# A change to a kernel

A Trainium2 kernel in raw Bass. Each change is traced through the code before it is run; then its result is given, and at the end why.

## The inputs

From the reference program:

~~~python
D_MODEL = 1024
BATCH = 1
SEQ = 1024
DEPTH = 2
DEC_BATCH = 8
DEC_SEQ = 8
PAST_LEN = 1024
PAGE_SIZE = 128
N_MIXERS = 2
N_A_LAYERS = (DEPTH + 1) // 2
N_B_LAYERS = DEPTH // 2
P_DIM = 256
EPS = 1e-6
ROPE_THETA = 10000.0
CHUNK = 128
A_WIDTH = 2 * D_MODEL
A_GROUPS = 8
A_GROUP_DIM = A_WIDTH // A_GROUPS
N_HEADS = 8
HEAD_DIM = D_MODEL // N_HEADS
N_KV_HEADS = 2
B_WIDTH = N_HEADS * HEAD_DIM
KV_WIDTH = N_KV_HEADS * HEAD_DIM
IDX_HEADS = 8
IDX_DIM = 64
TOPK_MAX = 256
Q_BLOCK = 128
B_SPLITS = (B_WIDTH, KV_WIDTH, KV_WIDTH, IDX_HEADS * IDX_DIM, IDX_DIM, IDX_HEADS, B_WIDTH)
B_IN = sum(B_SPLITS)
kernel_name = 'hybrid_gmlp_dsa_decode_step'
_drawn_inputs = setup_inputs
def setup_inputs(seed: int = 0) -> dict:
    key = jax.random.key(seed)
    ks = jax.random.split(key, 24)
    n_pages = PAST_LEN // PAGE_SIZE
    n_pool = (DEC_BATCH * n_pages * 5) // 4
    nrm = lambda k, shape, scale=1.0: jax.random.normal(k, shape, jnp.float32) * scale
    page_table = jax.random.permutation(ks[5], n_pool)[:DEC_BATCH * n_pages].reshape(DEC_BATCH, n_pages).astype(jnp.int32)
    return {
        'x_prompt': nrm(ks[0], (BATCH, SEQ, D_MODEL)),
        'x_sample': nrm(ks[1], (DEC_BATCH, DEC_SEQ, D_MODEL)),
        'cache_k': nrm(ks[2], (n_pool, N_B_LAYERS, PAGE_SIZE, N_KV_HEADS, HEAD_DIM)),
        'cache_v': nrm(ks[3], (n_pool, N_B_LAYERS, PAGE_SIZE, N_KV_HEADS, HEAD_DIM)),
        'cache_ik': nrm(ks[4], (n_pool, N_B_LAYERS, PAGE_SIZE, IDX_DIM)),
        'page_table': page_table,
        'p_prompt': nrm(ks[6], (DEPTH, BATCH, SEQ, P_DIM)),
        'p_sample': nrm(ks[7], (DEPTH, DEC_BATCH, DEC_SEQ, P_DIM)),
        'g_norm': 1.0 + nrm(ks[8], (DEPTH, D_MODEL), 0.05),
        'w_in_a': nrm(ks[9], (N_A_LAYERS, D_MODEL, 3 * A_WIDTH), D_MODEL ** -0.5),
        'w_s_a': nrm(ks[10], (N_A_LAYERS, A_GROUPS, CHUNK, CHUNK), CHUNK ** -0.5),
        'b_s_a': 1.0 + nrm(ks[11], (N_A_LAYERS, A_GROUPS, CHUNK), 0.1),
        'g_v_a': 1.0 + nrm(ks[12], (N_A_LAYERS, A_WIDTH), 0.05),
        'w_out_a': nrm(ks[13], (N_A_LAYERS, A_WIDTH, D_MODEL), A_WIDTH ** -0.5),
        'w_in_b': nrm(ks[14], (N_B_LAYERS, D_MODEL, B_IN), D_MODEL ** -0.5),
        'g_q_b': 1.0 + nrm(ks[15], (N_B_LAYERS, HEAD_DIM), 0.05),
        'g_k_b': 1.0 + nrm(ks[16], (N_B_LAYERS, HEAD_DIM), 0.05),
        'g_ik_b': 1.0 + nrm(ks[17], (N_B_LAYERS, IDX_DIM), 0.05),
        'w_out_b': nrm(ks[18], (N_B_LAYERS, B_WIDTH, D_MODEL), B_WIDTH ** -0.5),
        'g_pe': 1.0 + nrm(ks[19], (DEPTH, D_MODEL), 0.05),
        'w_pe_gate': nrm(ks[20], (DEPTH, D_MODEL, D_MODEL), D_MODEL ** -0.5),
        'w_pe_proj': nrm(ks[21], (DEPTH, P_DIM, D_MODEL), P_DIM ** -0.5),
    }
def setup_inputs(seed=0):
    import zlib
    import numpy as np
    out = dict(_drawn_inputs(seed))
    spreads = {}
    factors = {'g_q_b': 8.0, 'g_pe': 5.063}
    for name, (base, spread) in spreads.items():
        noise = np.random.default_rng([zlib.crc32(name.encode()), seed]).standard_normal(out[name].shape)
        drawn = base * np.exp(spread * noise) if base else spread * noise
        out[name] = __import__('jax').numpy.asarray(drawn.astype(out[name].dtype))
    for name, factor in factors.items():
        out[name] = (out[name] * factor).astype(out[name].dtype)
    return out
~~~

## The kernel

This version passes the check below. Parts that the changes do not touch are left out, as marked.

~~~python
from contextlib import ExitStack
import numpy as np
import concourse.bass as bass
from concourse import mybir
F32 = mybir.dt.float32
F32R = mybir.dt.float32r
BF16 = mybir.dt.bfloat16
I32 = mybir.dt.int32
U32 = mybir.dt.uint32
ALU = mybir.AluOpType
ACT = mybir.ActivationFunctionType
AX = mybir.AxisListType
P = 128
D = 1024
KD = D // P
SEQ, DEC_B, DEC_T = 1024, 8, 8
NS = DEC_B * DEC_T
NT = NS + SEQ
TP = NT + 4
NC3 = TP // 3
CHUNK = 128
NBLK = SEQ // CHUNK
# ... lines 23 to 30 left out
NH, DH, NKV, REP = 8, 128, 2, 4
IH, ID = 8, 64
# ... lines 33 to 37 left out
BANK = 512
GROUPS = [(0, 576, 4, True), (576, 516, 4, False)]
# ... lines 40 to 57 left out
        self.sems, self.before = sems, before
    def __getitem__(self, name):
        return self.sems[name]
    def at(self, name, value):
        return self.before[name] + value
class Tally:
    def __init__(self, eng, sem):
        self.eng, self.sem, self.n, self.i, self.per = eng, sem, 0, 0, 0
    def link(self, instruction):
        instruction.then_inc(self.sem, 1)
        self.n += 1
        self.eng.wait_ge(self.sem, self.i * self.per + self.n)
    def enter(self, i, per):
        self.i, self.per, self.at = i, per, self.n
    def leave(self, trips):
        assert self.n - self.at == self.per, (self.n - self.at, self.per)
        self.n = self.at + self.per * trips
        self.i = self.per = 0
def hybrid_trunk(nc, x_prompt, x_sample, cache_k, cache_v, cache_ik, page_table, p_prompt, p_sample,
# ... lines 77 to 81 left out
    with ctx:
        def sem(name):
            return ctx.enter_context(nc.semaphore(name))
        at = [(nc.sbuf_base + 63) // 64 * 64]
# ... lines 86 to 99 left out
        ident = fixed("ident", [P, P])
# ... lines 101 to 113 left out
        rbc = fixed("rbc", [P, TP])
# ... lines 115 to 118 left out
        D0, END = at[0], nc.sbuf_usable_end
# ... lines 120 to 147 left out
        H1 = D0 + 2 * KD * TP * 4
# ... lines 149 to 162 left out
        qT = pl("qT", [P, NH, TP])
        sc = pl("sc", [P, block_off(NBLK)])
        scs = pl("scs", [NS, SLS])
        swp = pl("swp", [P, TP])
        tq = pl("tq", [P, TP])
        sqt = pl("sqt", [P, TP])
# ... lines 169 to 176 left out
        pl = region(H1, H1 + NH * TP * 4)
        iqT = pl("iqT", [P, IH // 2, TP])
        csI, snI = pl("csI", [P, TP]), pl("snI", [P, TP])
        ikT = pl("ikT", [P, TP])
        iwT = nc.alloc_sbuf_tensor_at("iwT", [IH, TP], F32, offset=H1 + NH * TP * 4)
        pl = region(X0, X0 + KD * TP * 4)
# ... lines 183 to 189 left out
        pl = region(X0, X0 + KD * TP * 4)
        kT = pl("kT", [P, NKV, TP])
        vtok = pl("vtok", [P, 9, NKV * DH])
        csQ, snQ = pl("csQ", [P, TP]), pl("snQ", [P, TP])
        qb = pl("qb", [P, DEC_B, NKV, NS])
        kout = nc.alloc_sbuf_tensor_at("kout", [P, 9, NKV * DH], F32, offset=H1 + (IH // 2) * TP * 4)
        pl = region(D0, H1)
# ... lines 197 to 200 left out
        Ps = pl("Ps", [NS, SLS])
        PsT = pl("PsT", [P, 9, NS])
        amx, anb, asm, ars = (pl(n, [P, NBLK * NH]) for n in ("amx", "anb", "asm", "ars"))
        smx, snb, ssm, srs, qcol, nqcol = (pl(n, [NS, DEC_B]) for n in ("smx", "snb", "ssm", "srs", "qcol", "nqcol"))
        d8 = pl("d8", [NS, DEC_T])
# ... lines 206 to 213 stand in the diff
        def slot3(s):
            return PS[:, 3 * s:3 * s + 3, 0:NC3]
        def as3(ap):
            return ap.rearrange("p (b n) -> p b n", b=3)
        w_raw = [sem("w_raw0"), sem("w_raw1")]
        w_hi, w_lo = sem("w_hi"), sem("w_lo")
        w_used = sem("w_used")
        cst, cst_dma = sem("cst"), sem("cst_dma")
        dv, av, gv_ = sem("dv"), sem("av"), sem("gp_own")
        x_in = [sem(f"x_in{s}") for s in range(3)]
        x_tr, x_sq, x_ev, x_eva, x_dg = (sem(n) for n in ("x_tr", "x_sq", "x_ev", "x_eva", "x_dg"))
        ws_in, ws_tr, ws_ev, bd_in, gvb_in = (sem(n) for n in
                                                     ("ws_in", "ws_tr", "ws_ev", "bd_in", "gvb_in"))
        norm = {n: sem(f"norm_{n}") for n in ("sum", "rt", "hf", "hi", "lo")}
        turns = [Turn(norm, {n: (0, 2, 4, 7, 10)[t] if n in ("sum", "rt") else KD * t for n in norm})
                 for t in range(5)]
        nA, nG, nB = turns[0:2], [turns[2], turns[4]], turns[3]
        gmlp = {n: sem(f"A_{n}") for n in ("vev", "vtr", "vst", "vsq", "rv", "vs", "mix", "mt", "sz", "ut",
                                           "y", "yhi", "ylo", "xup")}
        sA = [Turn(gmlp, {n: g * {"vsq": 5, "rv": 1, "xup": KD}.get(n, KA) for n in gmlp}) for g in range(2)]
        vo_ok, vo_st = sem("vo_ok"), sem("vo_st")
        embed_sems = {n: sem(f"G_{n}") for n in ("pin", "pein", "ptr", "phi", "plo", "wph", "wpl", "pe", "sig",
# ... lines 236 to 238 left out
        stat = sem("stat")
        xs_out, xs_in, tabI, tabQ, pt_in = (sem(n) for n in ("xs_out", "xs_in", "tabI", "tabQ", "pt_in"))
        iq = {n: sem(f"iq_{n}") for n in ("swa", "t1d", "add")}
        qq = {n: sem(f"qq_{n}") for n in ("swa", "t1d", "add", "st", "end", "rt")}
        kk_ = {n: sem(f"k_{n}") for n in ("swa", "t1d", "sum", "rt", "done", "vev", "st")}
        tt_tr, tt_ev = sem("tt_tr"), sem("tt_ev")
        iw_tr, iw_ev = sem("iw_tr"), sem("iw_ev")
        sc_mm, sc_re, sc_ad, sc_ok = sem("sc_mm"), sem("sc_re"), sem("sc_ad"), sem("sc_ok")
# ... lines 247 to 253 stand in the diff
        kvp = [sem("kvp0"), sem("kvp1")]
        oy = {n: sem(f"oy_{n}") for n in ("y", "hi", "lo", "xup")}
        oy_turn = Turn(oy, {"lo": 0})
        xs = nc.dram_tensor("xs", [P, KD * TP], F32).ap()
        zs = nc.dram_tensor("zs", [KD, P, TP], F32).ap()
        tab = {n: nc.inline_tensor(a, name=n).ap() for n, a in
               zip(("tcI", "tsI", "tcQ", "tsQ"), rope_tables(ID // 2, 2) + rope_tables(DH // 2, 1))}
        STEPS = [(b, h) for b in range(NBLK) for h in range(NH)]
        PIECES = [(n, b, h, m) for n, (b, h) in enumerate(STEPS) for m in range((b + 4) // 4)]
        FIRST = [next(i for i, x in enumerate(PIECES) if x[0] == n) for n in range(len(STEPS))] + [len(PIECES)]
        SCORES = [(b, c, h) for b in range(2, NBLK) for c in range((b + 4) // 4) for h in range(IH)]
        y_tr, y_ev = sem("y_tr"), sem("y_ev")
        y_st = [sem("y_st0"), sem("y_st1")]
# ... lines 267 to 286 left out
        def norm_pe(pe, s, cols):
            for c, (a, n) in enumerate(cols):
                if c >= 2:
                    pe.wait_ge(s["rt"], s.at("rt", c - 1))
                nc.tensor.matmul(PS[:, 6 + c % 2, 0:n], ones[:], acc[:, a:a + n],
                                 start=True, stop=True).then_inc(s["sum"], 1)
        def norm_act(act, s, cols, hi):
            for c, (a, n) in enumerate(cols):
                act.wait_ge(s["sum"], s.at("sum", c + 1))
                nc.scalar.activation(rbc[:, a:a + n], PS[:, 6 + c % 2, 0:n], ACT.Sqrt,
                                     bias=eps[:], scale=1.0 / D).then_inc(s["rt"], 1)
# ... lines 298 to 301 left out
        def norm_dve(dve, own, s, cols, g, hf, hi, lo):
            a, n = cols[0][0], sum(c[1] for c in cols)
            dve.wait_ge(s["rt"], s.at("rt", len(cols)))
            own.link(nc.vector.reciprocal(rbc[:, a:a + n], rbc[:, a:a + n]))
            for k in range(KD + 1):
                if k < KD:
                    if k >= 2:
                        dve.wait_ge(s["lo"], s.at("lo", k - 1))
                    nc.vector.scalar_tensor_tensor(hf(k), xT[:, k, a:a + n], g(k), rbc[:, a:a + n],
                                                   ALU.mult, ALU.mult).then_inc(s["hf"], 1)
# ... lines 312 to 316 left out
        def group_cols(g):
            c0, n, _, _ = GROUPS[g]
# ... lines 319 to 321 left out
        def _(sp):
# ... lines 323 to 351 left out
            def gate_loads(layer):
# ... lines 353 to 355 left out
                sp.wait_ge(nG[layer]["sum"], nG[layer].at("sum", 3))
# ... lines 357 to 366 left out
            sp.wait_ge(nB["sum"], nB.at("sum", 3))
# ... lines 368 to 371 left out
            sp.wait_ge(nB["hf"], nB.at("hf", KD))
# ... lines 373 to 377 left out
            for b in range(DEC_B):
                if b >= 2:
                    sp.wait_ge(ss_["tr"], b - 1)
# ... lines 381 to 400 left out
            for base, off in ((U_Q, 0), (U_Z, ZOFF)):
                with sp.Fori(1 if base == U_Q else 0, NH // 2) as i:
                    for ff in range(2):
                        unit((base + ff) % 2, base + 2 * i + ff, pair(w_in_b[0], off, i, ff))
            for ff in range(2):
# ... lines 406 to 411 stand in the diff
                    page = sp.value_load(ptab[0:1, b * NPAGE + g:b * NPAGE + g + 1],
                                         min_val=0, max_val=cache_k.shape[0] - 1)
                    for dst, src in ((kpg, cache_k), (vpg, cache_v)):
                        sp.dma_start(dst[b % 2][:, g, :],
# ... lines 416 to 427 stand in the diff
            gate_loads(1)
            sp.wait_ge(kk_["st"], 16 * 6)
        @block.gpsimd
        def _(pool):
            own = Tally(pool, gv_)
# ... lines 433 to 435 left out
            nc.gpsimd.memset(xT[:, :, NT:TP], 0.0).then_inc(cst, 1)
            nc.gpsimd.memset(ss[:], 1.0).then_inc(cst, 1)
            nc.gpsimd.memset(sv[:], 1.0).then_inc(cst, 1)
            own.link(nc.gpsimd.memset(ident[:], 0.0))
            nc.gpsimd.affine_select(out=ident[:], in_=ident[:], compare_op=ALU.not_equal, fill=1.0, base=0,
# ... lines 441 to 467 left out
            for g in range(2):
                c0, n, _, _ = GROUPS[g]
# ... lines 470 to 473 left out
                pool.wait_ge(nA[g]["sum"], nA[g].at("sum", 2))
# ... lines 475 to 485 left out
            def gate_pool(layer, last):
                s, base = sG[layer], U_GATE[layer]
                pool.wait_ge(nG[layer]["sum"], nG[layer].at("sum", 3))
                own.link(nc.gpsimd.memset(acc[:], 0.0))
                nc.gpsimd.memset(pThi[:, :, NT:TP].bitcast(F32), 0.0).then_inc(s["plo"], 1)
                nc.gpsimd.memset(pTlo[:, :, NT:TP].bitcast(F32), 0.0).then_inc(s["plo"], 1)
# ... lines 492 to 504 left out
                else:
# ... lines 506 to 509 left out
                    own.leave(KD // 2)
# ... lines 511 to 519 left out
            nc.gpsimd.memset(iqb[:], 0.0).then_inc(ss_["pre"], 1)
            nscore = 0
            for b in range(2, NBLK):
                nscore += IH * ((b + 4) // 4)
                pool.wait_ge(sc_ad, nscore)
                d = slice(block_off(b) + b * P, block_off(b) + (b + 1) * P)
# ... lines 526 to 532 left out
                                    in_=new.rearrange("p (b t) -> p b t", t=DEC_T), compare_op=ALU.is_ge,
                                    fill=MASKED, base=DEC_T - 1, pattern=[[DEC_T, DEC_B], [0, DEC_T]],
                                    channel_multiplier=-1).then_inc(ss_["ok"], 1)
            for u in range(U_K + 1, U_Q + 1):
                split_lo(pool, u % 2, u)
            for base in (U_Q, U_Z):
# ... lines 539 to 545 stand in the diff
                for ff in range(2):
                    split_lo(pool, (U_O + ff + 1) % 2, U_O + 2 * i + ff + 1)
                    pool.wait_ge(oy["xup"], 2 * i + ff + 3)
                    add_squares(sqt[:], bass.ds(2 * i + ff, 1), 0, TP)
            own.leave(KD // 2)
            pool.sem_inc(stat, 1)
            gate_pool(1, True)
        @block.scalar
        def _(act):
# ... lines 555 to 560 left out
            act.sem_inc(z_ev, 2)
            act.wait_ge(cst, 7)
            for j in range(9):
# ... lines 564 to 570 left out
                nc.scalar.activation(xT[:, 4:8, c0:c0 + n],
                                     PSF[:, (2 * (j % 3) + 1) * BANK:(2 * (j % 3) + 2) * BANK]
# ... lines 573 to 578 left out
            for g in range(2):
# ... lines 580 to 600 left out
                nc.scalar.activation(rv[:], sv[:], ACT.Sqrt, bias=eps[:], scale=1.0 / AW).then_inc(s["rv"], 1)
# ... lines 602 to 661 left out
            with act.Fori(0, IH // 4) as i:
                for ff in range(2):
# ... lines 664 to 668 left out
                    swap(swp, ff, ID // 2, None).then_inc(iq["swa"], 1)
# ... lines 670 to 672 left out
            nc.scalar.activation(as3(sqt[0:ID, :]), slot3(0)[0:ID], ACT.Square).then_inc(kk_["swa"], 1)
# ... lines 674 to 679 left out
            def roots(n, dim):
                for c, (a, m) in enumerate(ALL_COLS):
                    act.wait_ge(kk_["sum"], 3 * n + c + 1)
# ... lines 683 to 685 left out
            for m, (b, c, h) in enumerate(SCORES):
# ... lines 687 to 690 left out
                nc.scalar.activation(pring[m % 2][:, 0:n], PS[:, m % 6, 0:n], ACT.Relu).then_inc(sc_re, 1)
            def ikT_evac(b):
                act.wait_ge(ss_["tr"], b + 1)
                if b >= 2:
                    act.wait_ge(ss_["mm"], b - 1)
                nc.scalar.activation(ikTb[b % 2][:], PSF[:, 6 * BANK:8 * BANK], ACT.Copy).then_inc(ss_["ev"], 1)
# ... lines 697 to 699 left out
            for b in range(DEC_B):
# ... lines 701 to 703 left out
                if b:
                    act.wait_ge(ss_["sum"], b)
                nc.scalar.activation(rels[:], PSF[0:NS, 3 * BANK:3 * BANK + SLS], ACT.Relu).then_inc(ss_["re"], 1)
            for g in range(NKV):
# ... lines 708 to 714 left out
                nc.scalar.activation(as3(sqt[:]), slot3(u % 2), ACT.Square).then_inc(kk_["swa"], 1)
                swap(swp, u % 2, DH // 2, gqk[:, 1:2]).then_inc(kk_["swa"], 1)
                roots(1 + g, DH)
            for g in range(NKV):
# ... lines 719 to 724 left out
                nc.scalar.activation(as3(sqt[:]), slot3(u % 2), ACT.Copy).then_inc(kk_["vev"], 1)
            act.wait_ge(tt_tr, 15)
            with act.Fori(0, NH // 2) as i:
                for ff in range(2):
# ... lines 729 to 735 left out
                    nc.scalar.activation(as3(sqt[:]), slot3(slot), ACT.Square)
                    swap(swp, slot, DH // 2, gqk[:, 0:1]).then_inc(qq["swa"], 1)
            act.wait_ge(qq["end"], 1)
            for rows, j in ((NS, slice(0, 1)), (P, slice(1, 9))):
                nc.scalar.activation(qs[0:rows, j, :], PS[0:rows, 7, 0:9 * NH].rearrange("p (j h) -> p j h", h=NH)[:, j],
                                     ACT.Sqrt, bias=eps[0:rows], scale=1.0 / DH).then_inc(qq["rt"], 1)
            act.wait_ge(qq["add"], 9)
            for f in range(KD):
                split_hi(act, (U_Z + f + 1) % 2, (U_Z + f + 1) // 2 + 1, U_Z + f + 1)
                act.wait_ge(w_used, U_Z + f + 1)
                if f >= 2:
                    act.wait_ge(z_st[f % 2], 16 * (f // 2))
                nc.scalar.activation(as3(zst[f % 2][:]), slot3((U_Z + f) % 2), ACT.Silu).then_inc(z_ev, 1)
                act.wait_ge(z_ev, f + 3)
                act.dma_start(zs[f], zst[f % 2][:]).then_inc(z_st[f % 2], 16)
            def pieces_out(n):
                for i in range(FIRST[n], FIRST[n + 1]):
                    _, b, h, m = PIECES[i]
                    k = min(4, b + 1 - 4 * m)
                    act.wait_ge(at_["tr"], i + 1)
                    if h % REP == 0 and n >= REP:
                        act.wait_ge(at_["pv"], n // REP)
                    nc.scalar.activation(PTs[:, 4 * m:4 * m + k, h % REP, :],
                                         PS[:, 4 + i % 2, 0:k * P].rearrange("p (k q) -> p k q", q=P),
                                         ACT.Copy).then_inc(at_["pt"], 1)
# ... lines 761 to 767 stand in the diff
            pieces_out(len(STEPS) - 1)
            act.wait_ge(sa["qc"], 1)
            nc.scalar.activation(qcol[:], PS[0:NS, 3, 0:DEC_B], ACT.Copy)
            nc.scalar.activation(nqcol[:], PS[0:NS, 3, 0:DEC_B], ACT.Copy, scale=-1.0).then_inc(sa["qc"], 1)
            def kT_evac(b):
                act.wait_ge(sa["kt"], b + 1)
                if b:
                    act.wait_ge(sa["s"], b)
                for g in range(NKV):
                    last = nc.scalar.activation(kTb[:, g, :], PSF[:, (4 + 2 * g) * BANK:(6 + 2 * g) * BANK], ACT.Copy)
                last.then_inc(sa["ke"], 1)
            kT_evac(0)
            for b in range(DEC_B):
                act.wait_ge(sa["nb"], b + 1)
                if b:
                    act.wait_ge(sa["tr"], b)
                nc.scalar.activation(Ps[:], PSF[0:NS, 0:SLS], ACT.Exp, bias=snb[:, b:b + 1], scale=qcol[:, b:b + 1],
                                     accum_out=ssm[:, b:b + 1]).then_inc(sa["ex"], 1)
                if b + 1 < DEC_B:
                    kT_evac(b + 1)
                act.wait_ge(sa["tr"], b + 1)
                if b:
                    act.wait_ge(sa["pv"], b)
                nc.scalar.activation(PsT[:, 0:8, :].rearrange("p k n -> p (k n)"), PS[:, 3, :], ACT.Copy)
                nc.scalar.activation(PsT[0:NS, 8, :], PS[0:NS, 2, 2 * NS:3 * NS], ACT.Copy).then_inc(sa["pt"], 1)
            for f in range(KD):
                act.wait_ge(oy["y"], f + 1)
                nc.scalar.activation(hhi[:, f, :], qT[:, f, :], ACT.Copy).then_inc(oy["hi"], 1)
            with act.Fori(0, KD // 2) as i:
# ... lines 797 to 803 left out
        def _(dve):
# ... lines 805 to 813 left out
            dve.sem_inc(oy["xup"], 2)
            dve.wait_ge(cst, 7)
            dve.wait_ge(cst_dma, 16 * 10)
            for j in range(9):
# ... lines 818 to 823 left out
                nc.vector.tensor_scalar(acc[0:n, c0:c0 + n], ident[0:n, 0:n], ss[0:n, j:j + 1], None,
                                        ALU.mult).then_inc(x_dg, 1)
            for g in range(2):
# ... lines 827 to 847 left out
                if has_s:
                    dve.wait_ge(gvb_in, 16)
                    nc.vector.scalar_tensor_tensor(
                        v_out[:].rearrange("p (f d) -> p f d", d=P), v_raw[0:NS, :, 4 * P:5 * P], rv[0:NS, 4:5],
                        gvb[:].rearrange("p (f d) -> p f d", d=P), ALU.mult, ALU.mult).then_inc(vo_ok, 1)
# ... lines 853 to 943 left out
            def rotate(s, used, f, slot, dst, cs, sn, g):
# ... lines 945 to 954 left out
                nc.vector.tensor_tensor(dst, tq[:], swp[:], ALU.add).then_inc(s["add"], 1)
# ... lines 956 to 968 left out
            nc.vector.tensor_tensor(ikT[:], ikT[:], rbc[:], ALU.mult).then_inc(kk_["done"], 1)
            def tokens_out(n, dst, width, off=0):
                for m in range(3):
# ... lines 972 to 975 left out
                    else:
                        nc.vector.tensor_copy(dst[0:NS, 0, off:off + width], PS[0:NS, 6, 0:width]).then_inc(tt_ev, 1)
# ... lines 978 to 984 left out
            dve.wait_ge(ss_["pre"], 1)
# ... lines 986 to 995 left out
            last.then_inc(ss_["pre"], 1)
            nc.vector.tensor_copy(repb[:].rearrange("p b (h t) -> p b h t", t=DEC_T),
                                  idv.broadcast_to((NS, DEC_B, NH, DEC_T))).then_inc(ss_["pre"], 1)
            for m, (b, c, h) in enumerate(SCORES):
# ... lines 1000 to 1002 left out
                if h == 0:
                    nc.vector.tensor_scalar(x, pring[m % 2][:, 0:n], iwt[:, 1 + b, h:h + 1], None,
                                            ALU.mult).then_inc(sc_ad, 1)
                else:
                    dve.wait_ge(sc_ad, m)
                    nc.vector.scalar_tensor_tensor(x, pring[m % 2][:, 0:n], iwt[:, 1 + b, h:h + 1], x,
                                                   ALU.mult, ALU.add).then_inc(sc_ad, 1)
            dve.wait_ge(ss_["sum"], DEC_B)
            nc.vector.tensor_copy(scs[:], PSF[0:NS, 0:SLS]).then_inc(ss_["cp"], 1)
            dve.wait_ge(tabQ, 32)
            for g in range(NKV):
# ... lines 1014 to 1023 left out
                own.link(nc.vector.tensor_tensor(kT[:, g, :], tq[:], rbc[:], ALU.mult))
# ... lines 1025 to 1031 left out
            def count(op, against):
                for rows, x, j in AREAS:
                    n = x.shape[1]
                    own.link(nc.vector.tensor_scalar(rbc[0:rows, 0:n], x,
# ... lines 1036 to 1040 left out
            own.link(nc.vector.tensor_scalar(tbit[:], sgn[:], -1.0, 1.0, ALU.mult, ALU.add))
            own.link(nc.vector.tensor_scalar(tbit[:], tbit[:], 31, 31, ALU.logical_shift_left, ALU.arith_shift_right))
            own.link(nc.vector.tensor_scalar(tbit[:], tbit[:], 0x7FFFFFFF, None, ALU.bitwise_and))
            own.link(nc.vector.tensor_scalar(sgn[:], sgn[:], 2.0, -1.0, ALU.mult, ALU.add))
            own.link(nc.vector.memset(cnt[NS:P, 6:7], 0.0))
            own.link(nc.vector.memset(bitc[:], 1 << 30))
            def search_bit():
                own.link(nc.vector.tensor_tensor(cand[:], tbit[:], bitc[:], ALU.bitwise_xor))
                own.link(nc.vector.tensor_tensor(thr[:], cand[:].bitcast(F32), sgn[:], ALU.mult))
                count(ALU.is_ge, thr)
                own.link(nc.vector.scalar_tensor_tensor(mbit[:], cnt[:], TOPK - 0.5, bitc[:], ALU.is_ge, ALU.mult))
                own.link(nc.vector.tensor_tensor(tbit[:], tbit[:], mbit[:], ALU.bitwise_xor))
                own.link(nc.vector.tensor_scalar(bitc[:], bitc[:], 1, None, ALU.logical_shift_right))
# ... lines 1054 to 1065 stand in the diff
                dve.wait_ge(qq["rt"], 2)
# ... lines 1067 to 1077 stand in the diff
            own.link(nc.vector.tensor_scalar(need[:], cnt[:], -1.0, float(TOPK), ALU.mult, ALU.add))
            for q in range(2):
                dve.wait_ge(z_st[q], 16 * (KD // 2))
            for rows, x, j in AREAS:
                n = x.shape[1]
                eq, cum, se = swp[0:rows, 0:n], tq[0:rows, 0:n], sqt[0:rows, 0:n]
                own.link(nc.vector.tensor_scalar(eq, x, thr[0:rows, j:j + 1], None, ALU.is_equal))
                own.link(nc.vector.tensor_tensor_scan(cum, eq, eq, 0.0, ALU.add, ALU.max))
                own.link(nc.vector.scalar_tensor_tensor(se, cum, need[0:rows, j:j + 1], eq, ALU.is_le, ALU.mult))
                own.link(nc.vector.scalar_tensor_tensor(cum, x, thr[0:rows, j:j + 1], se, ALU.is_gt, ALU.add))
                out = x if rows == P else scs[:].bitcast(BF16)[:, 0:SLS]
                own.link(nc.vector.tensor_scalar(out, cum, 1.0, BIG, ALU.subtract, ALU.mult))
            dve.wait_ge(cs_ok, 1)
            def mask_and_max(n):
                b, h = STEPS[n]
# ... lines 1093 to 1102 stand in the diff
            def normalise(n):
                b, h = STEPS[n]
# ... lines 1105 to 1111 stand in the diff
            def heads_out(i):
                b, g = i // NKV, i % NKV
                c0 = tile_cols(1 + b)[0]
                dve.wait_ge(at_["pv"], i + 1)
# ... lines 1116 to 1126 stand in the diff
                    nc.vector.tensor_copy(
                        qb[:, :, g, 32 * g + 8 * q:32 * g + 8 * q + 8],
                        qT[:, REP * g + q, 0:NS].rearrange("p (b t) -> p b t", t=DEC_T))
            idb = ident[0:NS, 0:NS].rearrange("p (b t) -> p b t", t=DEC_T)
            nc.vector.reduce_sum(bd8[:], idb, axis=AX.X)
            own.link(nc.vector.reduce_sum(d8[:], idb.rearrange("p b t -> p t b"), axis=AX.X))
            nc.vector.tensor_tensor(qa8[:], d8[:].unsqueeze(1).broadcast_to((NS, NH, DEC_T)),
                                    qs[0:NS, 0, :].unsqueeze(2).broadcast_to((NS, NH, DEC_T)), ALU.mult).then_inc(sa["pre"], 1)
            for b in range(DEC_B):
                dve.wait_ge(sa["s"], b + 1)
                own.link(nc.vector.reduce_max(smx[:, b:b + 1], PSF[0:NS, 0:SLS], axis=AX.X))
                dve.wait_ge(sa["qc"], 2)
                nc.vector.tensor_tensor(snb[:, b:b + 1], smx[:, b:b + 1], nqcol[:, b:b + 1], ALU.mult).then_inc(sa["nb"], 1)
                dve.wait_ge(sa["ex"], b + 1)
                own.link(nc.vector.reciprocal(srs[:, b:b + 1], ssm[:, b:b + 1]))
                nc.vector.tensor_scalar(Ps[:], Ps[:], srs[:, b:b + 1], None, ALU.mult).then_inc(sa["nr"], 1)
# ... lines 1143 to 1152 stand in the diff
            with dve.Fori(0, KD // 2) as i:
                for ff in range(2):
                    f = 2 * i + ff
                    dve.wait_ge(w_used, U_O + f + 1)
                    x = xT[:, bass.ds(f, 1), :].rearrange("p o (b n) -> p (o b) n", b=3)
                    nc.vector.tensor_tensor(x, slot3((U_O + ff) % 2), x, ALU.add).then_inc(oy["xup"], 1)
            gate_dve(1, True)
        @block.tensor
        def _(pe):
# ... lines 1162 to 1165 left out
            for j in range(9):
# ... lines 1167 to 1171 left out
                for k in range(KD):
                    tr = nc.tensor.transpose(PS[:, 2 * (j % 3) + k // 4, (k % 4) * P:(k % 4) * P + n],
                                             xstage[0:n, j % 3, k * P:(k + 1) * P], ident[0:n, 0:n])
                tr.then_inc(x_tr, 1)
            pe.wait_ge(ws_in, 16)
            for q in range(NGRP):
                tr = nc.tensor.transpose(PS[:, 6 + q // 4, (q % 4) * P:(q % 4 + 1) * P], wsraw[:, q, :], ident[:])
                if q % 4 == 3:
                    tr.then_inc(ws_tr, 1)
# ... lines 1181 to 1184 left out
            for g in range(2):
# ... lines 1186 to 1197 left out
                def v_transpose(f, ff):
                    pe.wait_ge(s["vev"], s.at("vev", f + 3))
                    pe.wait_ge(s["vst"], s.at("vst", f + 1))
                    for c in range(nch):
                        tr = nc.tensor.transpose(PS[:, 4 + 2 * ff, c * P:(c + 1) * P],
                                                 vtmp[ff][:, po + c * P:po + (c + 1) * P], ident[:])
                    if has_s:
                        tr = nc.tensor.transpose(PS[0:NS, 5 + 2 * ff, 0:P], vtmp[ff][:, 0:NS], ident[:])
                    tr.then_inc(s["vtr"], 1)
# ... lines 1207 to 1246 left out
            def gate_pe(layer, last):
# ... lines 1248 to 1250 left out
                for kk in range(2):
                    for m in range(3):
                        for j in (range(1 + 4 * m, 5 + 4 * m) if m < 2 else (0,)):
                            rows = NS if j == 0 else P
                            q = (j - 1) % 4 if j else 0
                            tr = nc.tensor.transpose(PS[:, 3 * kk + m, q * P:q * P + rows],
# ... lines 1257 to 1276 left out
                def transpose_out(f, ff):
                    pe.wait_ge(s["xup"], s.at("xup", f + 2))
                    for m in range(3):
                        pe.wait_ge(y_ev, 3 * f + 1 + m // 2)
                        for q in range(4 if m < 2 else 1):
                            c0, _ = tile_cols(1 + 4 * m + q if m < 2 else 0)
                            tr = nc.tensor.transpose(PS[:, 6 + m % 2, q * P:(q + 1) * P], xo[:, ff, c0:c0 + P],
# ... lines 1284 to 1331 left out
            def tokens(n, src, rows):
                for m in range(3):
                    if 3 * n + m >= 2:
                        pe.wait_ge(tt_ev, 3 * n + (1 if m == 2 else 0))
                    for q in range(4 if m < 2 else 1):
                        c0, cn = tile_cols(1 + 4 * m + q if m < 2 else 0)
                        tr = nc.tensor.transpose(PS[0:cn, 6 + m % 2, q * rows:(q + 1) * rows], src(c0, cn),
# ... lines 1339 to 1345 left out
            for j in range(9):
                c0, cn = tile_cols(j)
                tr = nc.tensor.transpose(PS[0:cn, 7, j * IH:(j + 1) * IH], iwT[:, c0:c0 + cn], ident[0:IH, 0:IH])
            tr.then_inc(iw_tr, 1)
# ... lines 1350 to 1360 left out
            pe.wait_ge(ss_["pre"], 3)
            for b in range(DEC_B):
                tr = nc.tensor.transpose(PS[0:NS, 5, b * NS:(b + 1) * NS], sbT[:, b, :], ident[0:NS, 0:NS])
            tr.then_inc(ss_["wt"], 1)
            PARTS = ((0, BANK), (BANK, BANK), (2 * BANK, NS))
            def ik_pages(b):
# ... lines 1367 to 1371 left out
                for g in range(NPAGE):
                    tr = nc.tensor.transpose(PS[:, 6 + g // 4, (g % 4) * P:(g % 4 + 1) * P],
                                             ikpg[b % 2][:, g].rearrange("p q d -> p (q d)"), ident[:])
                tr.then_inc(ss_["tr"], 1)
            def weigh(b):
# ... lines 1377 to 1380 left out
                mm.then_inc(ss_["sum"], 1)
# ... lines 1382 to 1418 left out
            with pe.Fori(0, NH // 2 - 1) as i:
# ... lines 1420 to 1423 left out
            q_unit(NH - 1, 1)
            q_sums(NH - 2)
            q_sums(NH - 1)
            pe.wait_ge(qq["st"], NH + 1)
            pe.sem_inc(qq["end"], 1)
            pe.wait_ge(qq["swa"], NH + 2)
            pe.wait_ge(qq["t1d"], NH + 2)
            with pe.Fori(0, KD // 2) as i:
                for ff in range(2):
                    pe.wait_ge(z_ev, 2 * i + ff + 1)
                    full_unit(U_Z + 2 * i + ff, (U_Z + ff) % 2)
            def logits(n):
                b, h = STEPS[n]
                w, c0 = (b + 1) * P, tile_cols(1 + b)[0]
                if n >= 2:
                    pe.wait_ge(at_["mx"], n - 1)
                for a in range(0, w, BANK):
                    m = min(BANK, w - a)
                    mm = nc.tensor.matmul(PS[:, 2 * (n % 2) + a // BANK, 0:m], qT[:, h, c0:c0 + P],
                                          kT[:, h // REP, NS + a:NS + a + m], start=True, stop=True)
                mm.then_inc(at_["s"], 1)
            pe.wait_ge(z_ev, KD + 2)
# ... lines 1446 to 1454 stand in the diff
                    if i >= 2:
# ... lines 1456 to 1462 stand in the diff
                    pe.wait_ge(at_["pt"], FIRST[n + 1])
                    if i >= 2:
                        pe.wait_ge(at_["o"], i - 1)
                    for k in range(b + 1):
                        mm = nc.tensor.matmul(PS[:, 6 + i % 2, :], vtok[:, 1 + k, g * DH:(g + 1) * DH],
                                              PTs[:, k].rearrange("p r q -> p (r q)"), start=k == 0, stop=k == b)
                    mm.then_inc(at_["pv"], 1)
            pe.wait_ge(at_["o"], NBLK * NKV)
            pe.wait_ge(sa["pre"], 1)
            nc.tensor.matmul(PS[0:NS, 3, 0:DEC_B], qa8[:].rearrange("p h t -> p (h t)"), bd8[:], start=True,
                             stop=True).then_inc(sa["qc"], 1)
            def k_pages(b):
                pe.wait_ge(kvp[b % 2], 16 * 2 * NPAGE * (b // 2 + 1))
                if b:
                    pe.wait_ge(sa["ke"], b)
                for g in range(NKV):
                    for j in range(NPAGE):
                        tr = nc.tensor.transpose(PS[:, 4 + 2 * g + j // 4, (j % 4) * P:(j % 4 + 1) * P],
                                                 kpg[b % 2][:, j, g * DH:(g + 1) * DH], ident[:])
                tr.then_inc(sa["kt"], 1)
            k_pages(0)
            pe.wait_ge(sa["qc"], 2)
            for b in range(DEC_B):
                pe.wait_ge(sa["ke"], b + 1)
                if b:
                    pe.wait_ge(sa["ex"], b)
                    pe.wait_ge(sa["pt"], b)
# ... lines 1490 to 1495 left out
                mm.then_inc(sa["s"], 1)
                if b + 1 < DEC_B:
                    k_pages(b + 1)
                pe.wait_ge(sa["nr"], b + 1)
                if b:
                    pe.wait_ge(sa["o"], b)
                for j in range(NPAGE):
                    nc.tensor.transpose(PS[:, 3, j * NS:(j + 1) * NS], Ps[:, j * P:(j + 1) * P], ident[0:NS, 0:NS])
                nc.tensor.transpose(PS[0:NS, 2, 2 * NS:3 * NS], Ps[:, PAST:SLS], ident[0:NS, 0:NS]).then_inc(sa["tr"], 1)
                pe.wait_ge(sa["pt"], b + 1)
# ... lines 1506 to 1511 left out
                mm.then_inc(sa["pv"], 1)
            pe.wait_ge(sa["o"], DEC_B)
            with pe.Fori(0, KD // 2) as i:
                for ff in range(2):
                    pe.wait_ge(oy["xup"], 2 * i + ff + 1)
# ... lines 1517 to 1538 left out
~~~

## The check

Each version is built for the chip and then run in the instruction-level simulator with its race detector on. The run must end, and the outputs must be finite and agree with the reference within bounds. A version can fail by a data race, a semaphore race, a deadlock, NaN or inf, wrong values, a read of memory that it has not written, or a refusal by the build. The simulator fills memory that was never written with NaN and refuses most reads of bytes that still belong to an earlier tile. The race detector takes semaphore waits and drains, with what follows from them, as order. Queue order serves between TensorE's matmuls and transposes, except in the row-tile case below; on another engine it does not order a compute instruction's write after an earlier compute instruction's read, whatever the distance. It also counts as data races, when nothing orders them, two engines on one PSUM bank and 32-partition quadrant, reads included; two matmuls from different row tiles of one tiling mode into one bank and quadrant; and two Pool instructions in which different Q7 cores both read or both write the same 16 partitions, the cores being counted from each operand's start partition. A wait on an engine's compute instruction covers its earlier compute instructions. Most reads of SBUF or PSUM bytes last written under another tensor's name are refused, padding included.

## Change 1, to the kernel above

~~~diff
--- before.py
+++ after.py
@@ -206,8 +206,12 @@
         bd8 = pl("bd8", [NS, DEC_B])
         qa8 = pl("qa8", [NS, NH, DEC_T])
         need = nc.alloc_sbuf_tensor_at("need", [P, 7], F32, offset=D0)
-        pring = [swp, tq]
+        pring = [swp, tq, sqt, rbc]
+        NR = len(pring)
         zst = [swp, tq]
+        zb = [nc.alloc_sbuf_tensor_at(f"zb{f}", [P, TP], F32,
+                                      offset=(H1 + NH * TP * 4 + f * TP * 4 if f < 3 else D0 + (f - 3) * TP * 4))
+              for f in range(6)] + [swp, tq]
         ptab = fixed_ptab
         PS = ctx.enter_context(nc.psum_tensor("PS", [P, 8, BANK], F32))
         PSF = PS[:].rearrange("p b n -> p (b n)")
@@ -247,7 +251,7 @@
         ikp = [sem("ikp0"), sem("ikp1")]
         ss_ = {n: sem(f"ss_{n}") for n in ("pre", "tr", "ev", "mm", "re", "sum", "wt", "cp", "ok")}
         cs_ok = sem("cs_ok")
-        z_ev, z_in = sem("z_ev"), [sem("z_in0"), sem("z_in1")]
+        z_ev, z_in = sem("z_ev"), [sem(f"z_in{f}") for f in range(KD)]
         z_st = [sem("z_st0"), sem("z_st1")]
         at_ = {n: sem(f"at_{n}") for n in ("s", "mx", "nb", "ex", "nr", "tr", "pt", "pv", "o")}
         sa = {n: sem(f"sa_{n}") for n in ("pre", "qc", "kt", "ke", "s", "mx", "nb", "ex", "nr", "tr", "pt", "pv", "o")}
@@ -406,6 +410,12 @@
                 unit((U_O + ff) % 2, U_O + ff, slab(w_out_b[0], 0, ff * P))
             sp.wait_ge(w_used, U_O)
             for b in range(DEC_B):
+                if b == 4:
+                    for q in range(2):
+                        sp.wait_ge(z_st[q], 16 * (KD // 2))
+                    sp.wait_ge(sa["pre"], 1)
+                for f in range(2 * b - 8, 2 * b - 6) if b >= 4 else ():
+                    sp.dma_start(zb[f][:], zs[f]).then_inc(z_in[f], 16)
                 if b >= 2:
                     sp.wait_ge(sa["pv"], b - 1)
                 for g in range(NPAGE):
@@ -416,12 +426,6 @@
                                      src[bass.ds(page, 1), 0].rearrange("a s g d -> s (a g d)")).then_inc(kvp[b % 2], 16)
             sp.wait_ge(sa["o"], DEC_B)
             sp.dma_start(xT[:].rearrange("p f n -> p (f n)"), xs).then_inc(xs_in, 16)
-            for q in range(2):
-                sp.wait_ge(z_st[q], 16 * (KD // 2))
-            for f in range(KD):
-                if f >= 2:
-                    sp.wait_ge(oy["y"], f - 1)
-                sp.dma_start(zst[f % 2][:], zs[f]).then_inc(z_in[f % 2], 16)
             with sp.Fori(1, KD // 2) as i:
                 for ff in range(2):
                     unit((U_O + ff) % 2, U_O + 2 * i + ff, pair(w_out_b[0], 0, i, ff))
@@ -539,7 +543,7 @@
                 with pool.Fori(0, NH // 2) as i:
                     for ff in range(2):
                         split_lo(pool, (base + ff + 1) % 2, base + 2 * i + ff + 1)
-            pool.wait_ge(nB["sum"], nB.at("sum", 3))
+            pool.wait_ge(sa["pre"], 1)
             own.link(nc.gpsimd.memset(acc[:], 0.0))
             with pool.Fori(0, KD // 2) as i:
                 own.enter(i, 4)
@@ -761,7 +765,7 @@
             for n, (b, h) in enumerate(STEPS):
                 w = (b + 1) * P
                 act.wait_ge(at_["nb"], n + 1)
-                nc.scalar.activation(pring[n % 2][:, 0:w], pring[n % 2][:, 0:w], ACT.Exp, bias=anb[:, n:n + 1],
+                nc.scalar.activation(pring[n % NR][:, 0:w], pring[n % NR][:, 0:w], ACT.Exp, bias=anb[:, n:n + 1],
                                      scale=qs[:, 1 + b, h:h + 1], accum_out=asm[:, n:n + 1]).then_inc(at_["ex"], 1)
                 if n:
                     pieces_out(n - 1)
@@ -1054,12 +1058,12 @@
             BIT_LINKS = 5 + 7
             dve.wait_ge(kk_["st"], 16 * 6)
             with dve.Fori(0, NH // 2) as i:
-                own.enter(i, 2 + 2 * 2 * BIT_LINKS)
+                own.enter(i, 2 + 2 * 1 * BIT_LINKS)
                 for ff in range(2):
                     f = 2 * i + ff
                     rotate(qq, U_Q + f, f, (U_Q + ff) % 2, qT[:, bass.ds(f, 1), :].rearrange("p o n -> p (o n)"),
                            csQ, snQ, gqk[:, 0:1])
-                    for _ in range(2):
+                    for _ in range(1):
                         search_bit()
             own.leave(NH // 2)
             for rows, j in ((NS, slice(0, 1)), (P, slice(1, 9))):
@@ -1067,11 +1071,11 @@
                 own.link(nc.vector.reciprocal(qs[0:rows, j, :], qs[0:rows, j, :]))
                 own.link(nc.vector.tensor_scalar(qs[0:rows, j, :], qs[0:rows, j, :], DH ** -0.5, None, ALU.mult))
                 own.link(nc.vector.tensor_scalar(nqs[0:rows, j, :], qs[0:rows, j, :], -1.0, None, ALU.mult))
-            with dve.Fori(0, 8) as i:
+            with dve.Fori(0, 12) as i:
                 own.enter(i, 2 * BIT_LINKS)
                 for _ in range(2):
                     search_bit()
-            own.leave(8)
+            own.leave(12)
             dve.wait_ge(w_used, U_O)
             own.link(nc.vector.tensor_tensor(thr[:], tbit[:].bitcast(F32), sgn[:], ALU.mult))
             count(ALU.is_gt, thr)
@@ -1093,10 +1097,10 @@
                 w = (b + 1) * P
                 off = caus[:, 2 * P - w:2 * P] if b < 2 else sc[:, block_off(b):block_off(b + 1)]
                 dve.wait_ge(at_["s"], n + 1)
-                if n >= 2:
-                    dve.wait_ge(at_["tr"], FIRST[n - 1])
+                if n >= NR:
+                    dve.wait_ge(at_["tr"], FIRST[n - NR + 1])
                 nc.vector.tensor_tensor_reduce(
-                    out=pring[n % 2][:, 0:w], in0=PSF[:, 2 * (n % 2) * BANK:2 * (n % 2) * BANK + w], in1=off,
+                    out=pring[n % NR][:, 0:w], in0=PSF[:, 2 * (n % 2) * BANK:2 * (n % 2) * BANK + w], in1=off,
                     scale=1.0, scalar=-3.0e38, op0=ALU.add, op1=ALU.max, accum_out=amx[:, n:n + 1]).then_inc(at_["mx"], 1)
                 dve.wait_ge(at_["mx"], n + 1)
                 nc.vector.tensor_tensor(anb[:, n:n + 1], amx[:, n:n + 1], nqs[:, 1 + b, h:h + 1], ALU.mult).then_inc(at_["nb"], 1)
@@ -1105,7 +1109,7 @@
                 w = (b + 1) * P
                 dve.wait_ge(at_["ex"], n + 1)
                 own.link(nc.vector.reciprocal(ars[:, n:n + 1], asm[:, n:n + 1]))
-                nc.vector.tensor_scalar(pring[n % 2][:, 0:w], pring[n % 2][:, 0:w], ars[:, n:n + 1], None,
+                nc.vector.tensor_scalar(pring[n % NR][:, 0:w], pring[n % NR][:, 0:w], ars[:, n:n + 1], None,
                                         ALU.mult).then_inc(at_["nr"], 1)
                 if h % REP == REP - 1 and n >= REP:
                     heads_out(n // REP - 1)
@@ -1116,11 +1120,15 @@
                 nc.vector.tensor_copy(qT[:, REP * g:REP * g + REP, c0:c0 + P],
                                       PS[:, 6 + i % 2, :].rearrange("p (r q) -> p r q", q=P)).then_inc(at_["o"], 1)
             mask_and_max(0)
+            mask_and_max(1)
             for n in range(len(STEPS)):
-                if n + 1 < len(STEPS):
-                    mask_and_max(n + 1)
+                if n + 2 < len(STEPS):
+                    mask_and_max(n + 2)
                 normalise(n)
             heads_out(NBLK * NKV - 1)
+            def gate_z(f, cols):
+                dve.wait_ge(z_in[f], 16)
+                return nc.vector.tensor_tensor(qT[:, f, cols], qT[:, f, cols], zb[f][:, cols], ALU.mult)
             own.link(nc.vector.memset(qb[:], 0.0))
             for g in range(NKV):
                 for q in range(REP):
@@ -1143,10 +1151,14 @@
                 dve.wait_ge(sa["pv"], b + 1)
                 nc.vector.tensor_copy(qT[:, :, b * DEC_T:(b + 1) * DEC_T],
                                       PS[:, 3, 0:NS].rearrange("p (h t) -> p h t", t=DEC_T)).then_inc(sa["o"], 1)
+                for f in range(2 * b - 10, 2 * b - 8) if b >= 5 else ():
+                    own.link(gate_z(f, slice(NS, TP)))
+            own.link(gate_z(KD - 2, slice(NS, TP)))
+            own.link(gate_z(KD - 1, slice(NS, TP)))
             dve.wait_ge(sa["o"], DEC_B)
             for f in range(KD):
-                dve.wait_ge(z_in[f % 2], 16 * (f // 2 + 1))
-                nc.vector.tensor_tensor(qT[:, f, :], qT[:, f, :], zst[f % 2][:], ALU.mult).then_inc(oy["y"], 1)
+                gate_z(f, slice(0, NS)).then_inc(oy["y"], 1)
+                dve.wait_ge(oy["y"], f + 1)
                 dve.wait_ge(oy["hi"], f + 1)
                 nc.vector.tensor_tensor(hlo[:, f, :], qT[:, f, :], hhi[:, f, :].bitcast(F32), ALU.subtract).then_inc(oy["lo"], 1)
             dve.wait_ge(xs_in, 16)
@@ -1446,9 +1458,10 @@
             pe.wait_ge(qq["rt"], 2)
             pe.wait_ge(qq["add"], NH + 1)
             logits(0)
+            logits(1)
             for n, (b, h) in enumerate(STEPS):
-                if n + 1 < len(STEPS):
-                    logits(n + 1)
+                if n + 2 < len(STEPS):
+                    logits(n + 2)
                 pe.wait_ge(at_["nr"], n + 1)
                 for i in range(FIRST[n], FIRST[n + 1]):
                     m = PIECES[i][3]
@@ -1456,7 +1469,7 @@
                         pe.wait_ge(at_["pt"], i - 1)
                     for k in range(4 * m, min(4 * m + 4, b + 1)):
                         tr = nc.tensor.transpose(PS[:, 4 + i % 2, (k - 4 * m) * P:(k - 4 * m + 1) * P],
-                                                 pring[n % 2][:, k * P:(k + 1) * P], ident[:])
+                                                 pring[n % NR][:, k * P:(k + 1) * P], ident[:])
                     tr.then_inc(at_["tr"], 1)
                 if h % REP == REP - 1:
                     i, g = n // REP, h // REP
~~~

### Trace

1. Hunks in order.
   - Buffers: `pring` grows from 2 to 4 (`swp`, `tq`, `sqt`, `rbc`). `zb` adds six aliased [P,TP] buffers plus `swp`, `tq`: three from H1+NH*TP*4, three from D0.
   - `z_in`: two semaphores become eight.
   - SP: z loads move from after `sa["o"]` into the page loop, at b = 4..7.
   - Pool: the memset of `acc` now waits for `sa["pre"]`.
   - ACT: exp uses slot n % NR.
   - DVE: threshold search is split 1 per head and 12 x 2 instead of 2 per head and 8 x 2.
   - DVE: `mask_and_max`, `normalise` use NR, and masking runs two steps ahead.
   - DVE: `gate_z` multiplies columns NS..TP during sample attention and columns 0..NS in the last loop.
   - PE: logits run two steps ahead, and transposes read slot n % NR.

2. Ring of four. `mask_and_max(n)` waits `at_["tr"]` for FIRST[n-3] when n >= 4. FIRST[n-3] counts the pieces of steps 0..n-4. At n=4, slot 0 was last read by the transposes of step 0, and the wait is for FIRST[1], exactly those. At n=63 it waits for FIRST[60], which covers step 59, the previous user of slot 3. Width is at most 1024 against TP = 1092. The slot closes.

3. Logits banks. `logits(n)` uses banks 2*(n%2) and the next one. It waits `at_["mx"]` >= n-1. `logits(2)` waits mx 1, the end of the DVE read of bank 0 in step 0. `logits(63)` waits mx 62, which is step 61. The two-bank pairs are safe.

4. Does the deeper lookahead form a cycle? PE step 0 issues `logits(2)`, needing mx 1, which DVE gives in `mask_and_max(0)`. DVE issues masks 0 and 1, then mask 2 (needs `at_["s"]` 3), then normalise 0. PE waits nr 1 only after issuing `logits(2)`, so both advance. In the middle, at n=10, DVE mask 12 waits for the transposes of step 8, and nr 9 was given by normalise 8. ACT exp 10 needs nb 11, already issued. At n=62, `n + 2 < 64` fails on both engines alike. `heads_out(j-1)` sits in normalise 4j+3 and waits pv j; that product needs `pieces_out(4j-1)`, issued behind exp 4j, whose nb is far ahead. No cycle.

5. Does `heads_out` overwrite queries still needed by logits? It writes heads of group g in block b after the pv of that group. All four logits of the group preceded their exp and transposes. Closed.

6. Search count. Before: 4 trips x 2 x 2 + 8 x 2 = 32. After: 4 x 2 x 1 + 12 x 2 = 32. Links per trip are 2 + 2*1*12 = 26, matching one 12-link search per `ff` plus the same two further links. `Tally.leave` agrees.

7. New early users of `sqt` and `rbc`. The DVE count and tie-break work on them is linked before the masks. ACT's last Square into `sqt` precedes the `swap` that carries `swa`, and the q sums precede `qq["rt"]`, awaited by DVE. Pool writes `sqt` in `add_squares` only after `oy["xup"]` reaches 3, far past attention. The Pool wait on `sa["pre"]` is met by DVE before sample attention; Pool's preceding loop already prepared unit U_O, and U_O+1 is not needed until the final product. No hang.

8. z loads. At b=4 SP waits both `z_st` at 64, then `sa["pre"]`. DVE gives `sa["pre"]` after `heads_out(15)`, hence after all pv. So ring slots `swp`, `tq` and `sc` are finished. Does SP block anything? Pages 2 and 3 need pv 1 and 2, later than `sa["pre"]`, so no. f=0,1 load at b=4, 2,3 at b=5, 4,5 at b=6, 6,7 at b=7; DVE uses 0,1 at b=5, 2,3 at b=6, 4,5 at b=7, and 6,7 after the loop. Each `z_in[f]` has one DMA and every wait on it is for 16, the full count that the Trainium skill's DMA page requires.

9. zb0..2 occupy 3*4368 = 13104 bytes from H1+NH*TP*4. `qT` fills NH*TP*4 from H1 if it is first there, and `sc` follows it. The body of `block_off` is left out; six masked blocks of 3..8 tiles would be 4224 floats, 16896 bytes, so `scs` would not be touched. `sc` has no reader after `mask_and_max(63)`.

10. zb3..5 occupy D0..D0+13104. Lines 197 to 200 are left out, so the attention buffer at D0 is unseen. `need` is at D0 and is live while pages 0 and 1 load, so the page buffers cannot start there; `PTs` (16384 bytes) fits, and is dead by `sa["pre"]`. During sample attention this seems sound.

11. Who else lives in D0..H1? H1 = D0 + 2*KD*TP*4, exactly two [P,KD,TP] fp32 tensors. `hhi[:, f, :]` is filled from the full `qT[:, f, :]`, and `hlo` likewise, so those two are the pair of that size. The waits agree: SP's page loads and DVE's use of `need` both follow `w_used` reaching U_O, the end of the units that read the split activations. The declaration is in an omitted line, but size and waits place `hhi` and `hlo` there.

12. Last loop by hand, with row f of one of the pair at D0 + f*4368.
    - f=0: `gate_z(0, slice(0, NS))` reads zb0 and gives y=1. ACT passes `oy["y"]` >= 1 and writes `hhi[:, 0, :]`; DVE waits hi 1 and writes `hlo[:, 0, :]`. Whichever tensor is first, its row 0 is D0..D0+4368, the bytes of zb3.
    - f=1 and f=2 overwrite zb4 and zb5 the same way.
    - f=3: `gate_z(3, slice(0, NS))` reads `zb[3][:, 0:64]`. `z_in[3]` has long been 16, so that wait passes, but the bytes now hold row 0 of `hhi` or `hlo`. The early pass consumed only columns 64..1091, so columns 0..63 of zb3 were still needed.

13. Is this a race or an ordered bad read? ACT's write precedes DVE's `wait_ge(oy["hi"], f + 1)` at f=0, which precedes the read at f=3. With `hlo` first, DVE's write of row 0 is followed by the wait for `hi` 2; ACT's second write needs y=2, but the DVE's own `lo` write is not awaited explicitly. With `hhi` first, the natural order, everything is ordered: the DMA of zb3 is covered by `z_in[3]`, and DVE's earlier read is covered by y=1. The read then finds bytes last written under another name, which is refused.

14. Forecast. The ring, banks, search and semaphore counts hold. The certain fault is zb3..5 sharing bytes with the output split rows 0..2 while columns 0..63 are still unread. The first such read is f=3 of the last loop, expected as a refused read of another tensor's data; wrong values would be the effect if it were allowed. The remaining doubt is the unseen placement of `hhi` and `hlo`.

Verdict before the run: it reads memory that it has not written, or goes out of bounds (chance of passing: 10 in 100).

### Result

The version was refused by the build.

~~~text
AssertionError: SBUF tensor zb1_162 offset=195664 not aligned to 32
  line 1549, in kernel: hybrid_trunk(nc, *args)
  line 212, in hybrid_trunk: zb = [nc.alloc_sbuf_tensor_at(f"zb{f}", [P, TP], F32,
~~~

## Trying a fix

The build refuses zb1 at offset 195664: 195664 / 32 = 6114.5. The new `zb` list spaces its buffers by TP*4 = 4368 bytes, which is 136.5 times 32, so zb1 fails and zb4 would fail next. Subtracting gives zb0 at 191296, H1 at 156352 and D0 at 86464, all multiples of 32. Only the two steps `f * TP * 4` and `(f - 3) * TP * 4` are at fault; each needs 16 bytes more, 4384 = 137 * 32. Steps 11 to 13 of the trace name a second fault that this refusal hides: rows 0 to 2 of the likely `hhi` at D0 overwrite zb3..5 before columns 0..63 are read. All eight short gates must therefore finish before `oy["y"]` releases ACT. Moving zb3..5 instead would need space that the printed lines do not show.

~~~diff
--- before.py
+++ after.py
@@ -211,5 +211,6 @@
         zst = [swp, tq]
         zb = [nc.alloc_sbuf_tensor_at(f"zb{f}", [P, TP], F32,
-                                      offset=(H1 + NH * TP * 4 + f * TP * 4 if f < 3 else D0 + (f - 3) * TP * 4))
+                                      offset=(H1 + NH * TP * 4 + f * (TP * 4 + 16) if f < 3
+                                              else D0 + (f - 3) * (TP * 4 + 16)))
               for f in range(6)] + [swp, tq]
         ptab = fixed_ptab
@@ -1158,6 +1159,7 @@
             dve.wait_ge(sa["o"], DEC_B)
             for f in range(KD):
-                gate_z(f, slice(0, NS)).then_inc(oy["y"], 1)
-                dve.wait_ge(oy["y"], f + 1)
+                own.link(gate_z(f, slice(0, NS)))
+            dve.sem_inc(oy["y"], KD)
+            for f in range(KD):
                 dve.wait_ge(oy["hi"], f + 1)
                 nc.vector.tensor_tensor(hlo[:, f, :], qT[:, f, :], hhi[:, f, :].bitcast(F32), ALU.subtract).then_inc(oy["lo"], 1)
~~~

Offsets become multiples of 32, and each group of three ends 13136 bytes past its base, inside the 16896 bytes expected of `sc` and the 16384 of `PTs`. Every gate is awaited through `own` before the single increment of `oy["y"]` by 8, which satisfies all of ACT's waits, so neither split tensor can overwrite an unread gate. The remaining risks are the unseen placements at D0 and after `qT`, and some ordering of the deeper ring in omitted lines. Chance of passing: 73 in 100.

The patched version passed the check.

The run confirms that the padded offsets build and that the whole passes; the patched version was not run on a chip. The 16-byte padding cures the refusal. The loop hunk, not tested alone, rests on a guess at left-out lines. It adds more order than needed: not "all eight short gates", only the reads of zb3..5 had to precede the overwrites. By the same guess, "Moving zb3..5" would not need more space either, since the two groups could exchange bases.

## Why change 1 failed

The builder requires an SBUF offset to be a multiple of 32. The rule comes from the message; the Trainium skill's SBUF page gives a separate rule, element alignment of an operand. Before the change `zst` only named `swp` and `tq`, which `pl` places, so no printed explicit offset held an odd multiple of a row.

On a chip. The build refuses this version, so no program exists and nothing reaches a chip.

The trace in hindsight. Step 9 computed `3*4368` and step 12 placed rows at multiples of 4368, yet neither divided that step by 32. Of the other printed explicit offsets, `need` sits at `D0` itself, and `iwT` and `kout` add `NH * TP * 4` = 34944 or `(IH // 2) * TP * 4` = 17472 to `H1`, both multiples of 32; only odd multiples of a row fail.

Step 14 called the overwrite of `zb3` certain, though step 11 had inferred the placement of `hhi` and `hlo` by size. That fault was never run: the build stopped first, and the patched version reads every gate before `oy["y"]` releases ACT, so its pass does not show whether the fault was there.

To carry over. When a change places tensors with `alloc_sbuf_tensor_at`, take each offset modulo the builder's 32 bytes, for every index where the offset is a multiple of a row length, before tracing any lifetime.
